# A change to a kernel

A Trainium2 kernel in raw Bass. Each change is traced through the code before it is run; then its result is given, and at the end why.

## The inputs

From the reference program:

~~~python
D_MODEL = 2048
BATCH = 1
SEQ = 512
DEPTH = 1
GRID_W = 64
CTX_LEN = 256
MLA_HEADS = 8
MLA_NOPE = 128
MLA_ROPE = 64
MLA_QK_DIM = MLA_NOPE + MLA_ROPE
MLA_V = 128
MLA_Q_RANK = 512
MLA_KV_RANK = 256
NA_HEADS = 8
NA_HEAD_DIM = 128
NA_KH = 8
NA_KW = 16
MLA_OUT = MLA_HEADS * MLA_V
NA_WIDTH = NA_HEADS * NA_HEAD_DIM
MIX_WIDTH = MLA_OUT + NA_WIDTH
IN_MLA = MLA_Q_RANK + MLA_KV_RANK + MLA_ROPE
IN_WIDTH = IN_MLA + 3 * NA_WIDTH
N_EXPERTS = 16
EC_CAPACITY_FACTOR = 2
D_EXPERT = 1024
ROPE_THETA = 10000.0
EPS = 1e-6
Q_BLOCK = 128
N_MOD = 6
MLA_SCALE = MLA_QK_DIM ** -0.5
NA_SCALE = NA_HEAD_DIM ** -0.5
kernel_name = "hybrid_mla_natten_ec_moe_dit"
_drawn_inputs = setup_inputs
def setup_inputs(seed: int = 0) -> dict:
    key = jax.random.key(seed)
    ks = jax.random.split(key, 32)
    f32 = jnp.float32
    D = D_MODEL
    def nrm(k, shape, scale):
        return jax.random.normal(k, shape, f32) * scale
    def gain(k, shape):
        return 1.0 + 0.02 * jax.random.normal(k, shape, f32)
    return {
        "x": nrm(ks[0], (BATCH, SEQ, D), 1.0),
        "c": nrm(ks[1], (BATCH, D), 1.0),
        "ctx": nrm(ks[2], (BATCH, CTX_LEN, D), 1.0),
        "c_ctx": nrm(ks[3], (D,), 1.0),
        "w_mod": nrm(ks[4], (DEPTH, D, N_MOD * D), 0.5 * D ** -0.5),
        "b_mod": nrm(ks[5], (DEPTH, N_MOD * D), 0.01),
        "g_norm1": gain(ks[6], (DEPTH, D)),
        "w_in": nrm(ks[7], (DEPTH, D, IN_WIDTH), D ** -0.5),
        "g_qa": gain(ks[8], (DEPTH, MLA_Q_RANK)),
        "w_qb": nrm(ks[9], (DEPTH, MLA_Q_RANK, MLA_HEADS * MLA_QK_DIM), MLA_Q_RANK ** -0.5),
        "g_kva": gain(ks[10], (DEPTH, MLA_KV_RANK)),
        "w_kvb": nrm(ks[11], (DEPTH, MLA_KV_RANK, MLA_HEADS * (MLA_NOPE + MLA_V)), MLA_KV_RANK ** -0.5),
        "g_q_mla": gain(ks[12], (DEPTH, MLA_QK_DIM)),
        "g_k_mla": gain(ks[13], (DEPTH, MLA_QK_DIM)),
        "g_q_na": gain(ks[14], (DEPTH, NA_HEAD_DIM)),
        "g_k_na": gain(ks[15], (DEPTH, NA_HEAD_DIM)),
        "rpb_na": nrm(ks[16], (DEPTH, NA_HEADS, 2 * NA_KH - 1, 2 * NA_KW - 1), 0.1),
        "g_out_mla": gain(ks[17], (DEPTH, MLA_OUT)),
        "g_out_na": gain(ks[18], (DEPTH, NA_WIDTH)),
        "w_out": nrm(ks[19], (DEPTH, MIX_WIDTH, D), MIX_WIDTH ** -0.5),
        "g_norm2": gain(ks[20], (DEPTH, D)),
        "w_router": nrm(ks[21], (DEPTH, D, N_EXPERTS), D ** -0.5),
        "w_gate": nrm(ks[22], (DEPTH, N_EXPERTS, D, D_EXPERT), D ** -0.5),
        "w_up": nrm(ks[23], (DEPTH, N_EXPERTS, D, D_EXPERT), D ** -0.5),
        "w_down": nrm(ks[24], (DEPTH, N_EXPERTS, D_EXPERT, D), D_EXPERT ** -0.5),
    }
def setup_inputs(seed=0):
    import zlib
    import numpy as np
    out = dict(_drawn_inputs(seed))
    spreads = {}
    factors = {'b_mod': 3.359,
     'g_norm1': 8.0,
     'g_qa': 8.0,
     'g_kva': 8.0,
     'g_q_mla': 8.0,
     'g_k_mla': 8.0,
     'g_q_na': 8.0,
     'g_k_na': 8.0,
     'rpb_na': 8.0,
     'g_out_mla': 8.0,
     'g_out_na': 8.0,
     'g_norm2': 8.0}
    for name, (base, spread) in spreads.items():
        noise = np.random.default_rng([zlib.crc32(name.encode()), seed]).standard_normal(out[name].shape)
        drawn = base * np.exp(spread * noise) if base else spread * noise
        out[name] = __import__('jax').numpy.asarray(drawn.astype(out[name].dtype))
    for name, factor in factors.items():
        out[name] = (out[name] * factor).astype(out[name].dtype)
    return out
~~~

## The kernel

This version passes the check below. Parts that the changes do not touch are left out, as marked.

~~~python
from contextlib import ExitStack
import numpy as np
import concourse.bass as bass
from concourse import mybir
F32 = mybir.dt.float32
F32R = mybir.dt.float32r
U32 = mybir.dt.uint32
ALU = mybir.AluOpType
ACT = mybir.ActivationFunctionType
AX = mybir.AxisListType
P = 128
D = 2048
KD = D // P
# ... lines 14 to 38 left out
NB = 512
MODB = D // NB
# ... lines 41 to 44 left out
RING = 7
# ... lines 46 to 50 left out
SLOT_AT = [4, 5, 0, 2, 6, 7, 1, 3, 8, 12]
# ... lines 52 to 87 left out
BLOCK_AT = [SLOTS.index((W_NA + 4 * b, 0)) for b in range(N_BLOCKS)]
def acc_at(s, lag):
    return LAST_OF.get(s - lag)
def turn_lag(n):
    return 5 if n < Q_ACC else 3
def turn_at(s, lag):
    for n in (acc_at(s, lag + 3), acc_at(s, lag + 5)):
        if n is not None and turn_lag(n) + lag == s - SLOT_OF[n]:
# ... lines 96 to 103 left out
MODS = 16
MOD_OPS = MODS * KD
MOD_LAG = 4
# ... lines 107 to 109 left out
def mod_schedule():
    total = sum(slot_time(s) for s in range(MOD_FIRST, MOD_LAST))
    done, at, plan = 0, 0.0, {}
    for s in range(MOD_FIRST, MOD_LAST):
        at += slot_time(s)
        upto = min(MOD_OPS, -int(-MOD_OPS * at // total))
        plan[s] = list(range(done, upto))
        done = upto
    assert done == MOD_OPS
    return plan
MOD_AT = mod_schedule()
MOD_SLOT = {j: s for s, js in MOD_AT.items() for j in js}
def mod_is_row(mb):
# ... lines 123 to 130 stand in the diff
FIRST_A = {1: 0, 2: 2, 3: 4, 5: 7}
FIRST_B = {1: 1, 2: 3, 3: 5, 4: 6, 5: 8, 6: 9}
FIRST_TURNS = {2: (0, 1), 3: (2, 3), 4: (4, 5), 5: (6,), 6: (7, 8), 7: (9,)}
PREP = LT + AT
SPLITS = 4
PADS = 4
EARLY = HEADS - 1
def attention_plan():
    plan = []
    for h in range(HEADS):
        g = h + 1
        proj_a, proj_b, turns_at = (FIRST_A, FIRST_B, FIRST_TURNS) if h == 0 else (PROJ_A, PROJ_B, TURNS)
        for u in range(UNITS):
# ... lines 144 to 174 left out
def first_prep(s):
    at = s - BLOCK_AT[5]
    if at < 0:
        return []
    steps = []
    if at % 2 == 0 and at // 2 < PREP:
        steps.append(("proj", 0, at // 2))
    i = (at - 3) // 2
    if at >= 3 and at % 2 == 1 and i < PREP:
        steps += [("norm", 0, i)] * (i >= LT) + [("prep_turn", 0, i)]
    return steps
def out_plan():
    plan, rows = [], 0
    for n in range(8 * LT):
        plan.append(("project", n // LT, n % LT))
        for lag, kind in ((1, "x1_turn"), (2, "route")):
            if n >= lag and (n - lag) // LT % 2 and n - lag < 8 * LT - LT:
                plan.append((kind, (n - lag) // LT // 2, (n - lag) % LT))
# ... lines 193 to 199 left out
class Arena:
    def __init__(self, tensor):
        self.tensor = tensor
    def take(self, at, *dims):
        at = int(at)
        n = int(np.prod(dims))
        flat = self.tensor[:, at:at + n]
        if len(dims) == 1:
            return flat
        names = "abc"[:len(dims)]
        sizes = dict(zip(names[1:], dims[1:]))
        return flat.rearrange(f"p ({' '.join(names)}) -> p {' '.join(names)}", **sizes)
def build_layer(nc, t, out):
    ctx = ExitStack()
    with ctx:
        def sb(name, shape, dt=F32):
            return ctx.enter_context(nc.sbuf_tensor(name, shape, dt))
# ... lines 217 to 222 left out
        modrow_d = dram("modrow_d", (2, D))
# ... lines 224 to 226 left out
        x1_d = [dram(f"x1_d{i}", (SEQ, HALF)) for i in range(2)]
        K = 256
        arena = Arena(sb("arena", [P, ARENA_KB * K]))
        arena_at = nc.sbuf_base - 4 * ARENA_KB * K
        def own(name, at, *dims, dt=F32R):
            return nc.alloc_sbuf_tensor_at(name, [P, *dims], dt, offset=arena_at + 4 * int(at))[:]
        xT = own("xT", 0, KD, TOK, dt=F32)
        h_lo = own("h_lo", 0, KD, TOK)
        h_hi = own("h_hi", 48 * K, KD, TOK)
        mod_a = [arena.take((96 + 8 * i) * K, KQ, NB) for i in range(MOD_RING)]
        sq = [own(f"sq{i}", (168.5 + 3 * i) * K, TOK, dt=F32) for i in range(2)]
        sqsum, rowsum = own("sqsum", 174.5 * K, TOK, dt=F32), arena.take(177.5 * K, TOK)
        diag = [arena.take(180.5 * K + i * P, P) for i in range(2)]
# ... lines 240 to 246 stand in the diff
        kpe_rot = arena.take(134 * K, AT, ROPE)
        norm_q = [arena.take((135.5 + 2 * i) * K, Q_RANK) for i in range(2)]
        norm_kv = [arena.take((139.5 + i) * K, KV_RANK) for i in range(2)]
        na_nrm = [arena.take((135.5 + 2 * i) * K, 4, NA_D) for i in range(2)]
        w_raw = [own(f"wr{i}", (144.5 + 8 * i) * K, KQ * NB, dt=F32) for i in range(3)]
        w_lo = [own(f"wl{i}", (144.5 + 8 * i) * K, KQ * NB) for i in range(3)]
        w_hi = [own(f"wh{i}", (168.5 + 8 * i) * K, KQ * NB) for i in range(2)]
        stage = [arena.take((184.5 + 2 * i) * K, NB) for i in range(3)]
        mix_hi = own("mix_hi", 0, KD, SEQ)
        mix_lo = own("mix_lo", 32 * K, KD, SEQ)
        wo_raw = [own(f"wor{i}", (64 + 32 * i) * K, KD // 2, NB, dt=F32) for i in range(2)]
        wo_lo = [own(f"wol{i}", (64 + 32 * i) * K, KD // 2, NB) for i in range(2)]
        wo_hi = [own(f"woh{i}", (80 + 32 * i) * K, KD // 2, NB) for i in range(2)]
# ... lines 260 to 291 left out
        acc = [arena.take((16 * SLOT_AT[RING - 1 + i // 2] + 8 * (i % 2)) * K, D) for i in range(LT)]
# ... lines 293 to 304 left out
        cst = sb("cst", [P, CONSTS])
        def const(name, *dims):
            at, n = CONST_AT[name]
            flat = cst[:, at:at + n]
            return flat if len(dims) < 2 else flat.rearrange("p (a b) -> p a b", b=dims[1])
        ident, sel = const("ident"), const("sel")
        cos2, sin2 = const("cos2", LT, ROPE), const("sin2", LT, ROPE)
        g1, g2, gqa, gkva, gq_b, gkt_b = (const(n) for n in ("g1", "g2", "gqa", "gkva", "gq_b", "gkt_b"))
        gk_nope, gqn, gkn, gout = (const(n) for n in ("gk_nope", "gqn", "gkn", "gout"))
        bcol, bcol2 = const("bcol"), const("bcol2")
        slot_no, token_no = const("slot_no"), const("token_no", LT, 2)
        ones = sb("ones", [P, P])
        ccol = sb("ccol", [P, 2, KD])
        cexp = sb("cexp", [P, 2, KD])
        csil = sb("csil", [P, KD, 32])
        memberT = nc.alloc_sbuf_tensor_at("memberT", [P, SEQ], F32R, offset=nc.sbuf_base - 4 * KD * 32)[:]
        modcol = sb("modcol", [P, 2 * KD, 2])
        mul1 = sb("mul1", [P, KD, 2])
        modcol2 = sb("modcol2", [P, 2 * KD])
        mul2 = sb("mul2", [P, KD])
        shift2 = modcol2[:, 0:KD]
# ... lines 326 to 332 stand in the diff
        rope_t = sb("rope_t", [P, 2, ROPE])
        kpe_eps = sb("kpe_eps", [P, AT])
        lbrow = sb("lbrow", [1, N_EXP])
        lbias = sb("lbias", [P, N_EXP])
        logits = sb("logits", [P, LT, N_EXP])
        probs_r = sb("probs_r", [P, LT, N_EXP])
        picked_t = logits
        slot_t = rope_t[:, 0, :].rearrange("p (a b) -> p a b", b=N_EXP)
        affT = brow
        topv = arena.take(158 * K, CAP)[0:N_EXP]
        g_now = st[:, 26:28]
        rows_idx = [st[:, a:a + 1].bitcast(U32) for a in (28, 24)]
        rows_rs = [st[:, a:a + 1] for a in (29, 25)]
# ... lines 346 to 354 left out
        o_ss = sb("o_ss", [P, UNITS, HEADS])
        e_ss = sb("e_ss", [P, LT, MODB])
# ... lines 357 to 362 left out
        MJ = ps("MJ", [P, 512])
# ... lines 364 to 367 left out
        def y_bank(n):
            return (MJ[:], TR[:])[n] if n < 2 else bank(n - 2)
# ... lines 370 to 373 left out
        M_JUNK = MJ[:, 256:256 + QK]
# ... lines 375 to 393 left out
        brow_in, mod_step, mc_full, mc_free, modrow_out = (sem(n) for n in ("brow_in", "mod_step", "mc_full", "mc_free", "modrow_out"))
# ... lines 395 to 457 left out
        def _(sp):
# ... lines 459 to 482 left out
            def load_mod(m):
                mb, kq = m // 4, m % 4
                if m >= 2:
                    sp.wait_ge(mod_step, 4 * (m - 1))
                if mod_is_row(mb) and kq == 0:
                    if mb == 0:
                        sp.wait_ge(filled, 4)
                    else:
                        before = mb - 1 if mod_is_row(mb - 1) else MODB - 1
                        sp.wait_ge(mod_step, KD * before + 1)
                    sp.dma_start(brow[0:1, :], t["b_mod"][:, bass.ts(2 * MODB + mb, NB)]).then_inc(brow_in, 16)
                sp.dma_start(mod_b[m % 2], mod_piece(2 * MODB + mb, kq)).then_inc(mb_in[m % 2], 16)
# ... lines 495 to 498 left out
            def load_na(g):
                s, a = na_in[g % 2], g % 2
                cols = slice(g * NA_D, (g + 1) * NA_D)
# ... lines 502 to 506 left out
                sp.dma_start(na_v[a][:, 1:1 + inner, :],
                             v_d[P - HALO:P - HALO + inner * P, cols].rearrange("(c p) d -> p c d", p=P)).then_inc(s, 16)
                sp.dma_start(na_v[a][0:HALO, 1 + inner, :], v_d[SEQ - HALO:SEQ, cols]).then_inc(s, 16)
                sp.dma_start(na_v[a][:, NA_CHUNKS - 2:NA_CHUNKS, :], v_d[SEQ:TOK, cols].rearrange("(c p) d -> p c d", p=P)).then_inc(s, 16)
            def load_w_out(p):
                sp.dma_start(wo_raw[p % 2], t["w_out"][p // 2, p % 2].rearrange("p (k n) -> p k n", n=NB)).then_inc(wo_in[p % 2], 16)
            load_mod(0)
            load_mod(1)
            load_w(5)
            for w in range(W_KV, NW):
                if w + 2 < NW:
                    load_w(w + 2)
                for m in range(2, 4 * MODS):
                    if SLOTS[MOD_SLOT[4 * (m - 2) + 3]][0] == w:
# ... lines 521 to 527 stand in the diff
            sp.wait_ge(tq_full, V_ACC)
            wait_spilled(sp, V_ACC - Q_ACC + AT)
            load_na(0)
            wait_used(sp, NW - 1)
            load_qkv(1)
            load_bias(1)
            load_w_out(0)
            wait_spilled(sp, N_ACC - Q_ACC)
            load_na(1)
            for g in range(2, HEADS):
                sp.wait_ge(mj_full, PREP * (g - 1))
                load_qkv(g)
                sp.wait_ge(pv_full, UNITS * (g - 1))
                load_bias(g)
                load_na(g)
            sp.wait_ge(mj_full, PREP * HEADS)
# ... lines 544 to 550 stand in the diff
            sp.dma_start(tri, t["tri"]).then_inc(router_in, 16)
            sp.wait_ge(ot_full, UNITS * HEADS)
            sp.wait_ge(o_free, UNITS * HEADS)
            sp.dma_start(x1[:], t["tokens"].rearrange("(t p) n -> p t n", p=P)).then_inc(xr_in, 16)
            def moe_load(n):
                sp.dma_start(moe_row[moe_slot(n)], moe_piece(n // PIECES, n % PIECES)).then_inc(moe_in[moe_slot(n)], 16)
            sp.wait_ge(tr_free, PREP * HEADS)
            moe_load(0)
            for p in range(2, 2 * MODB):
                sp.wait_ge(y_full, LT * (p - 1))
                load_w_out(p)
                if p >= 3 and p % 2:
                    nb = p // 2 - 1
                    cols = slice(nb * NB, (nb + 1) * NB)
# ... lines 565 to 577 left out
            for n in range(PRE, PAIRS * PIECES):
                before = n - PRE if n < PRE + WIDE else n - WIDE if n < PRE + WIDE + RING else n - RING
                sp.wait_ge(moe_used, before + 1)
                if n == PRE + WIDE:
                    sp.dma_start(gate2_b[:], modrow_d[1:2, :].partition_broadcast(P)).then_inc(gate2_in, 16)
                moe_load(n)
            for b in range(MODB):
                cols = slice(b * NB, (b + 1) * NB)
                for tile in range(LT):
                    sp.wait_ge(acc_done, 16 * (PAIRS - 1) + LT * b + tile + 1)
                    sp.dma_start(by_tokens(out[0], tile, cols), acc[tile][:, cols]).then_inc(out_done, 16)
            sp.wait_ge(out_done, 16 * MODB * LT)
        @block.tensor
        def _(pe):
            def mod_quarter(pos, kq):
# ... lines 593 to 596 left out
                for j in range(4):
                    mm = pe.matmul(MODBANK[pos % 2][32 * j:32 * j + 32, :], csil[:, 4 * kq + j, :], mod_a[n % MOD_RING][:, j, :],
                                   start=(kq == 0), stop=(kq == 3))
                mm.then_inc(ma_used, 1)
            def mod_columns(pos):
# ... lines 602 to 606 left out
                for i in range(4):
                    mm = pe.matmul(MJ[:, 2 * i:2 * i + 2], moda_sum[:, i * P:(i + 1) * P], sel[:], start=True, stop=True)
                mm.then_inc(ma_col, 1)
            def three_passes(dst, k, tile, w, j, n, first, last):
                rows = slice(tile * P, (tile + 1) * P)
                cols = slice(j * n, (j + 1) * n)
# ... lines 613 to 632 left out
            pe.matmul(RSTD_BANK, ones[:], sqsum[:, 0:SEQ], start=True, stop=True)
            pe.matmul(TR[:, 0:CTX], ones[:], sqsum[:, SEQ:TOK], start=True, stop=True).then_inc(ss_step, 1)
# ... lines 635 to 637 left out
            for tile in range(AT):
                mm = pe.matmul(MJ[:, 8 + tile:9 + tile], rowsum[0:1, tile * P:(tile + 1) * P], ones[0:1, 0:1], start=True, stop=True)
# ... lines 640 to 642 left out
            for tile in range(AT):
                pe.wait_ge(diag_set, tile + 1)
                dst = RSTD_BANK[:, tile * P:(tile + 1) * P] if tile < LT else TR[:, (tile - LT) * P:(tile - LT + 1) * P]
                pe.matmul(dst, ones[:], diag[tile % 2], start=True, stop=True).then_inc(rb_full, 1)
# ... lines 647 to 659 left out
                    qa_step(k + 1)
            qa_step(KD - 2)
            qa_step(KD - 1)
            def turn(n):
                pe.wait_ge(nrm_done, n + 1)
                if n:
                    pe.wait_ge(tq_free, n)
                if n < LT:
                    src = [norm_q[n % 2][:, i * P:(i + 1) * P] for i in range(4)]
                elif n < Q_ACC:
                    src = [norm_kv[n % 2][:, i * P:(i + 1) * P] for i in range(2)]
                else:
                    src = [na_nrm[n % 2][:, i, :] for i in range(4)]
# ... lines 673 to 687 stand in the diff
                if m:
                    pe.wait_ge(mj_taken, m)
                if i == 0:
# ... lines 691 to 697 stand in the diff
                                       start=(k == 0), stop=(k == Q_RANK // P - 1))
                else:
                    for k in range(KV_RANK // P):
                        mm = pe.matmul(MJ[:, 0:NOPE + VD], ckvT[:, k, (i - LT) * P:(i - LT + 1) * P], wkv[g % 2][:, k, :],
                                       start=(k == 0), stop=(k == KV_RANK // P - 1))
                mm.then_inc(mj_full, 1)
            def turn_prep(g, i):
                m = PREP * g + i
                if m:
                    pe.wait_ge(tr_free, m)
                else:
                    pe.wait_ge(tq_free, V_ACC)
                if i < LT:
# ... lines 711 to 713 left out
                pe.transpose(TR[:, 0:P], m_nrm[:, i % 3, 0:NOPE], ident[:])
                pe.transpose(TR[:, P:2 * P], m_nrm[:, i % 3, NOPE:NOPE + 2 * ROPE], ident[:]).then_inc(tr_full, 1)
            pe.wait_ge(ma_free, 2 * MODB)
            for s in range(S_FROM, S_TO):
# ... lines 718 to 725 left out
                        before = n - 6
                        if before < V_ACC:
                            pe.wait_ge(acc_free, before + 1)
                        else:
                            pe.wait_ge(v_free, before - V_ACC + 1)
                    cols = KV_N if w < W_NA else NB
                    for j in range(KQ):
                        k = 4 * (w % 4) + j
                        mm = three_passes(bank(n)[:, 0:cols], k, tile, w, j, cols, k == 0, k == KD - 1)
                    if w % 4 == 3:
                        mm.then_inc(acc_full, 1)
                    elif tile == tiles_of(w) - 1:
                        mm.then_inc(w_used, 1)
# ... lines 739 to 746 stand in the diff
                    elif kind == "prep_turn":
                        turn_prep(g, i)
            def scores(h, u):
                n, tile, a = UNITS * h + u, u // 2, h % 2
                cols = slice(tile * P, (tile + 1) * P)
                if u == 0:
                    pe.wait_ge(tr_free, PREP * (h + 1) - 1)
                    if h < 2:
                        pe.wait_ge(pads_set, PADS * (h + 1))
                if n < 2:
                    pe.wait_ge(v_free, N_ACC - V_ACC - (4, 3)[n])
                if u % 2 == 0:
                    if n >= 2:
# ... lines 760 to 764 left out
                    for part in range(2):
                        keys = slice(part * KEYS_2 // 2, (part + 1) * KEYS_2 // 2)
                        for c in range(2):
                            half = slice(c * ROPE, (c + 1) * ROPE)
# ... lines 769 to 778 left out
            def turn_probs(h, u):
# ... lines 780 to 786 left out
                for j in range(chunks):
                    mm = pe.transpose(dst[:, j * P:(j + 1) * P], src[:, j * P:(j + 1) * P], ident[:])
# ... lines 789 to 801 left out
            def turn_out(h, u):
                n = UNITS * h + u
                pe.wait_ge(o_set, n + 1)
                pe.transpose(OT[u % 2], o_sb[:, n % 2, :], ident[:]).then_inc(ot_full, 1)
            def project(p, tile, steps):
# ... lines 807 to 810 left out
                cols = slice(tile * P, (tile + 1) * P)
# ... lines 812 to 842 left out
            def turn_x1(nb, tile):
# ... lines 844 to 849 left out
                for i in range(4):
                    k = 4 * nb + i
                    mm = pe.transpose(TR[:, i * P:(i + 1) * P], x1[:, tile, k * P:(k + 1) * P], ident[:])
                mm.then_inc(xt_full, 1)
            def route(nb, tile):
# ... lines 855 to 860 left out
                for i in range(4):
                    k = 4 * nb + i
                    mm = pe.matmul(MJ[:, 0:N_EXP], x1T[r % 2][:, i, :], w_route[:, k, :], start=(i == 0), stop=(i == 3))
                mm.then_inc(lg_part, 1)
            def keep_clock(n):
                for i in range(n):
                    pe.matmul(TM[:, NB:NB + P], ident[:], ones[:], start=True, stop=True)
            def shift_part():
# ... lines 869 to 871 left out
                for k in range(KD):
                    mm = pe.matmul(MJ[0:1, 128:128 + N_EXP], shift2[:, k:k + 1], w_router[:, k, :], start=(k == 0), stop=(k == KD - 1))
                mm.then_inc(lb_full, 1)
            def spread_shift():
                pe.wait_ge(lb_set, 1)
                pe.matmul(MJ[:, 160:160 + N_EXP], ones[0:1, :], lbrow[:], start=True, stop=True).then_inc(lb_full, 1)
            def turn_aff(tile):
# ... lines 879 to 882 left out
                pe.transpose(AFF[tile % 2][0:N_EXP, 0:P], probs_r[:, tile, 0:N_EXP], ident[:]).then_inc(at_full, 1)
# ... lines 884 to 910 left out
            for tile in range(LT):
                mm = pe.transpose(SN[:, tile * N_EXP:(tile + 1) * N_EXP], picked[:, tile * P:(tile + 1) * P], ident[0:N_EXP, 0:N_EXP])
# ... lines 913 to 917 left out
            for i in range(LT):
                mm = pe.matmul(TN[:, i * N_EXP:LT * N_EXP], ones[:] if i else tri[:], flat[:, 0:(LT - i) * N_EXP],
# ... lines 920 to 922 left out
            def gather_first(k):
# ... lines 924 to 928 left out
                if k >= KD // 2:
                    if k == KD // 2:
                        pe.wait_ge(rows_set, 1)
                    at = (k - KD // 2) * P
                    pe.transpose((TR, MJ)[k % 2][:, 0:P], rows_0[:, at:at + P], ident[:]).then_inc(xt2_full, 1)
                    return
                for tile in range(LT):
                    mm = pe.matmul((TR, MJ)[k % 2][:, 0:P], x1[:, tile, k * P:(k + 1) * P], member[:, tile, :],
                                   start=(tile == 0), stop=(tile == LT - 1))
                mm.then_inc(xt2_full, 1)
            def gather(pair, q):
# ... lines 940 to 945 left out
                dst = (TR, MJ)[q % 2]
                if pair == 1:
                    if q == 0:
                        pe.wait_ge(rows_set, 2)
                    for i in range(4):
                        k = 4 * q + i
                        mm = pe.transpose(dst[:, i * P:(i + 1) * P], rows_1[:, k * P:(k + 1) * P], ident[:])
# ... lines 953 to 974 left out
            def turn_member(pair):
                pe.wait_ge(xt2_free, KD * (pair + 1))
                for tile in range(LT):
                    mm = pe.transpose(MJ[:, tile * P:(tile + 1) * P], member[:, tile, :], ident[:])
# ... lines 979 to 1004 left out
            def turn_act(pair):
# ... lines 1006 to 1008 left out
                for q in range(2):
# ... lines 1010 to 1012 left out
                    for i in range(4):
                        f = 4 * q + i
                        mm = pe.transpose(SN[:, i * P:(i + 1) * P] if q == 0 else TN[:, i * P:(i + 1) * P],
                                          act[:, f * P:(f + 1) * P], ident[:])
# ... lines 1017 to 1065 left out
        def _(sc):
# ... lines 1067 to 1144 left out
            def square_prep(g, i):
# ... lines 1146 to 1151 left out
                if i < LT:
                    c = 4 * (g % 2) + i
                    sc.activation(M_JUNK, MJ[:, 0:QK], ACT.Square, accum_out=q_ss[:, c:c + 1]).then_inc(mj_squared, 1)
                else:
                    sc.copy(m_v[g % 2][:, i - LT, :], MJ[:, NOPE:NOPE + VD])
                    sc.activation(M_JUNK[:, 0:NOPE], MJ[:, 0:NOPE], ACT.Square,
                                  accum_out=k_ss[:, i % 2:i % 2 + 1]).then_inc(mj_squared, 1)
            for s in range(S_FROM, S_TO):
                if 0 <= s < len(SLOTS):
                    w, tile = SLOTS[s]
                    if tile == 0 and w + 1 < NW:
                        high(w + 1)
                n = acc_at(s, 1)
                if n is not None and n < V_ACC:
                    squares(n)
                elif n is not None:
                    take_v(n)
# ... lines 1169 to 1179 stand in the diff
            def softmax_exp(h, u):
                n, tile = UNITS * h + u, u // 2
                sc.wait_ge(mx_done, n + 1)
                if n >= 2:
                    sc.wait_ge(t_full, n - 1)
                if u % 2 == 0:
                    c = 4 * (h % 2) + tile
                    sc.wait_ge(m_rsd, PREP * h + tile + 1)
                    sc.activation(probs_m.rearrange("p (a b) -> p a b", b=KEYS_2), SM_KEYS, ACT.Exp, bias=nmx[:, 0:1], scale=q_rs[:, c:c + 1],
                                  accum_out=lsum[:, n % 4:n % 4 + 1]).then_inc(exp_done, 1)
                else:
                    sc.activation(probs_n, biased, ACT.Exp, bias=nmx[:, 1:2], accum_out=lsum[:, n % 4:n % 4 + 1]).then_inc(exp_done, 1)
            def take_turned(h, u):
# ... lines 1193 to 1220 left out
            def high_w_out(p, c):
                two = slice(2 * c, 2 * c + 2)
# ... lines 1223 to 1250 left out
            def router_exp(tile):
                one = slice(tile % 2, tile % 2 + 1)
# ... lines 1253 to 1275 left out
            for pair in range(PAIRS):
# ... lines 1277 to 1282 left out
                sc.copy(memberT, MJ[:]).then_inc(mt_set, 1)
# ... lines 1284 to 1292 left out
        def _(po):
            po.memset(ones[:], 1.0).then_inc(filled, 1)
            po.memset(halves[:], -0.5).then_inc(filled, 1)
            po.memset(csil[:], 0.0).then_inc(filled, 1)
# ... lines 1297 to 1302 left out
            def rotate(dst, rows, tile, scratch, done, n0, twice=False):
# ... lines 1304 to 1311 left out
                return po.tensor_tensor(dst, turned, crossed, ALU.add)
            def roots(n):
# ... lines 1314 to 1316 left out
                one = slice(n % 2, n % 2 + 1)
                if n < LT:
                    po.tensor_scalar(qa_ms[:, one], qa_ss[:, one], 1.0 / Q_RANK, EPS, ALU.mult, ALU.add).then_inc(ms_done, 1)
                    po.wait_ge(ms_done, n + 1)
                    root(qa_ms[:, one], qa_rstd[:, one], rs_done)
                elif n < Q_ACC:
                    c, tile = 2 * (n % 2), n - LT
                    po.tensor_scalar(kpe_eps[:, tile:tile + 1], b_ss[:, c + 1:c + 2], 1.0 / QK, EPS, ALU.mult, ALU.add)
                    po.tensor_scalar(b_ms[:, one], b_ss[:, c:c + 1], 1.0 / KV_RANK, EPS, ALU.mult, ALU.add).then_inc(ms_done, 1)
                    po.wait_ge(ms_done, n + 1)
                    root(b_ms[:, one], b_rstd[:, one], rs_done)
                else:
                    four = slice(4 * (n % 2), 4 * (n % 2) + 4)
                    po.tensor_scalar(n_ms[:, four], n_ss[:, four], 1.0 / NA_D, EPS, ALU.mult, ALU.add).then_inc(ms_done, 1)
                    po.wait_ge(ms_done, n + 1)
                    root(n_ms[:, four], n_rs[:, four], rs_done, 4)
# ... lines 1333 to 1337 left out
            def root_prep(g, i):
                m = PREP * g + i
                po.wait_ge(mj_squared, m + 1)
                if i < LT:
                    one = slice(4 * (g % 2) + i, 4 * (g % 2) + i + 1)
                    po.tensor_scalar(q_ms[:, one], q_ss[:, one], 1.0 / QK, EPS, ALU.mult, ALU.add).then_inc(m_msd, 1)
# ... lines 1344 to 1354 left out
                else:
                    one = slice(i % 2, i % 2 + 1)
                    if g or i >= LT + 2:
                        po.wait_ge(m_nrmd, AT * g + max(i - LT - 1, 0))
                    po.tensor_scalar(k_ms[:, one], k_ss[:, one], 1.0 / QK, kpe_eps[:, i - LT:i - LT + 1], ALU.mult, ALU.add).then_inc(m_msd, 1)
# ... lines 1360 to 1370 left out
            for s in range(S_FROM, S_TO):
# ... lines 1372 to 1377 left out
                if s == BLOCK_AT[5] - 1:
                    po.wait_ge(tq_full, V_ACC)
                    po.wait_ge(mod_step, MOD_OPS)
# ... lines 1381 to 1390 left out
            po.tensor_scalar(g_ms, g_ss, 1.0 / (HEADS * VD), EPS, ALU.mult, ALU.add).then_inc(g_rsd, 1)
            po.wait_ge(g_rsd, 1)
            root(g_ms, g_rs, g_rsd, 2 * LT)
            for tile in range(LT):
                one = slice(tile, tile + 1)
                po.wait_ge(e_sumd, tile + 1)
                po.tensor_scalar(e_ms[:, one], e_sum[:, one], 1.0 / D, EPS, ALU.mult, ALU.add).then_inc(e_msd, 1)
# ... lines 1398 to 1409 left out
        def _(ve):
            ve.wait_ge(c_step, 1)
            ve.tensor_scalar(cexp[:], cexp[:], 1.0, None, ALU.add).then_inc(c_step, 1)
# ... lines 1413 to 1416 left out
            ve.tensor_tensor(csil[:, :, 0:2].rearrange("p k c -> p c k"), ccol[:], cexp[:], ALU.mult).then_inc(c_step, 1)
            for k in range(1, KD):
# ... lines 1419 to 1421 left out
                ve.tensor_tensor(sqsum, sqsum, sq[k % 2], ALU.add).then_inc(x_add, 1)
# ... lines 1423 to 1427 left out
            def mod_columns(pos):
                two = slice(MOD_K * pos, MOD_K * pos + MOD_K)
                ve.wait_ge(ma_col, pos + 1)
                ve.tensor_tensor(modcol.rearrange("p (s k) c -> p s k c", s=2)[:, :, two, :],
                                 MJ[:, 0:8].rearrange("p (s k c) -> p s k c", s=2, k=MOD_K),
                                 bcol.rearrange("p (s k) -> p s k", s=2)[:, :, two].unsqueeze(3).broadcast_to([P, 2, MOD_K, 2]),
                                 ALU.add).then_inc(ma_free, 1)
# ... lines 1435 to 1444 left out
            ve.tensor_scalar(x_ms, MJ[:, 8:8 + AT], 1.0 / D, EPS, ALU.mult, ALU.add).then_inc(ss_step, 1)
            ve.wait_ge(ss_step, 5)
            for tile in range(AT):
                if tile >= 2:
                    ve.wait_ge(rb_full, tile - 1)
                ve.tensor_scalar(diag[tile % 2], ident, x_rstd[:, tile:tile + 1], None, ALU.mult).then_inc(diag_set, 1)
# ... lines 1451 to 1455 left out
            def low_part(pos, c, i):
                k, (lo, hi) = MOD_K * pos + i, HALVES[c]
                ve.wait_ge(hi_set, 4 * pos + 2 * c + i + 1)
                ve.scalar_tensor_tensor(h_lo[:, k, lo:hi], xT[:, k, lo:hi], modcol[:, k, c:c + 1], h_hi[:, k, lo:hi].bitcast(F32),
                                        ALU.add, ALU.subtract).then_inc(lo_set, 1)
            for pos in range(2 * MODB):
                two = slice(MOD_K * pos, MOD_K * pos + MOD_K)
                scale = slice(KD + MOD_K * pos, KD + MOD_K * pos + MOD_K)
# ... lines 1464 to 1466 left out
                ve.scalar_tensor_tensor(mul1[:, two, :], modcol[:, scale, :], 1.0, g1[:, two].unsqueeze(2).broadcast_to([P, MOD_K, 2]),
                                        ALU.add, ALU.mult).then_inc(mul_set, 1)
# ... lines 1469 to 1483 left out
            def normed(n):
                one = slice(n % 2, n % 2 + 1)
# ... lines 1486 to 1489 left out
                    ve.tensor_scalar(norm_q[n % 2], bank(n), qa_rstd[:, one], None, ALU.mult).then_inc(nrm_done, 1)
                elif n < Q_ACC:
                    tile = n - LT
                    ve.wait_ge(ss_done, n + 1)
                    ve.tensor_tensor(kpe_rot[:, tile, :], bank(n)[:, KV_RANK:KV_N], gkt_b[:], ALU.mult).then_inc(kpe_g, 1)
                    ve.wait_ge(rs_done, n + 1)
                    ve.tensor_scalar(norm_kv[n % 2], bank(n)[:, 0:KV_RANK], b_rstd[:, one], None, ALU.mult).then_inc(nrm_done, 1)
                else:
                    ve.wait_ge(rs_done, n + 1)
                    four = n_rs[:, 4 * (n % 2):4 * (n % 2) + 4]
                    ve.tensor_tensor(na_nrm[n % 2], bank(n).rearrange("p (a b) -> p a b", b=P),
                                     four.unsqueeze(2).broadcast_to([P, 4, P]), ALU.mult).then_inc(nrm_done, 1)
                ve.wait_ge(nrm_done, n + 1)
                ve.engine_nop().then_inc(acc_free, 1)
            def mod_op(j):
                mb, k = j // KD, j % KD
                acc, c = modacc[mb % 2], csil[:, k, 0:1]
                piece, row = j // 4, mod_b[j // 4 % 2][:, k % 4, :]
# ... lines 1508 to 1515 stand in the diff
                    else:
                        ve.tensor_scalar(acc, row, c, None, ALU.mult).then_inc(mod_step, 1)
# ... lines 1518 to 1532 stand in the diff
                if i < LT:
                    ve.tensor_tensor(m_nrm[:, i % 3, 0:QK], MJ[:, 0:QK], gq_b[:], ALU.mult).then_inc(mj_taken, 1)
                else:
                    if g or i >= LT + 2:
                        ve.wait_ge(m_nrmd, AT * g + max(i - LT - 1, 0))
                    ve.tensor_copy(m_raw[:, i % 2, :], MJ[:, 0:NOPE]).then_inc(mj_taken, 1)
            def norm_prep(g, i):
                ve.wait_ge(m_rsd, PREP * g + i + 1)
                ve.wait_ge(mj_taken, PREP * g + i + 1)
                one = k_rs[:, i % 2:i % 2 + 1]
                ve.tensor_scalar(m_nrm[:, i % 3, 0:NOPE], m_raw[:, i % 2, :], one, None, ALU.mult)
                both = m_nrm[:, i % 3, NOPE:NOPE + 2 * ROPE].rearrange("p (a b) -> p a b", b=ROPE)
                ve.tensor_scalar(both, kpe_rot[:, i - LT, :].unsqueeze(1).broadcast_to([P, 2, ROPE]), one, None,
                                 ALU.mult).then_inc(m_nrmd, 1)
            def turned_prep(g, i):
                a = g % 2
                ve.wait_ge(tr_full, PREP * g + i + 1)
                if i < LT:
                    cols = slice(i * P, (i + 1) * P)
                    ve.tensor_copy(m_qT[a][:, cols], TR[:, 0:P])
                    ve.tensor_copy(m_q2T[a][:, cols], TR[:, P:2 * P]).then_inc(tr_free, 1)
                else:
                    cols = slice((i - LT) * P, (i - LT + 1) * P)
                    c, at = divmod((i - LT) * P, KEYS_2)
                    half = slice(c * ROPE, (c + 1) * ROPE)
                    ve.tensor_scalar(m_kT[a][:, cols], TR[:, 0:P], gk_nope[:, 0:1], None, ALU.mult)
                    ve.tensor_copy(m_k2T[a][half, at:at + P], TR[half, P:2 * P]).then_inc(tr_free, 1)
            ve.wait_ge(gains_set, 2)
            for s in range(S_FROM, S_TO):
                if 0 <= s < len(SLOTS):
                    w, tile = SLOTS[s]
                    if tile == 0 and w + 1 < NW:
                        low(w + 1)
                n = acc_at(s, 2)
                if n is not None and n < V_ACC:
# ... lines 1568 to 1575 stand in the diff
                    elif kind == "norm":
                        if i == LT:
                            ve.wait_ge(kpe_done, LT)
                        norm_prep(g, i)
                    elif kind == "prep_turn":
                        turned_prep(g, i)
            def row_max(h, u):
                n, tile = UNITS * h + u, u // 2
                ve.wait_ge(s_full, n + 1)
                if u % 2 == 0:
                    c = 4 * (h % 2) + tile
                    ve.tensor_reduce(mx[:, 0:1], SM_KEYS, AX.XY, ALU.max).then_inc(mx_part, 1)
                    ve.wait_ge(m_rsd, PREP * h + tile + 1)
                    ve.wait_ge(mx_part, 3 * (n // 2) + 1)
# ... lines 1590 to 1592 left out
                else:
# ... lines 1594 to 1596 left out
                    ve.tensor_tensor_reduce(biased[:, 0:WIN], SN[:, 0:WIN], bias_w[h % 2][:, tile, :], 1.0, NEG,
                                            ALU.add, ALU.max, mx[:, 1:2]).then_inc(mx_part, 1)
# ... lines 1599 to 1602 left out
            def take_turned(h, u):
                n = UNITS * h + u
                ve.wait_ge(exp_done, n + 1)
                one = slice(n % 4, n % 4 + 1)
# ... lines 1607 to 1616 left out
            def low_out(h, u):
                n, tile = UNITS * h + u, u // 2
                k, cols = (u % 2) * HEADS + h, slice(tile * P, (tile + 1) * P)
# ... lines 1620 to 1622 left out
            def low_w_out(p, c):
                two = slice(2 * c, 2 * c + 2)
# ... lines 1625 to 1643 left out
            ve.tensor_reduce(g_ss, o_ss[:], AX.X, ALU.add).then_inc(g_sum, 1)
            ve.wait_ge(m_rope, LT * HEADS)
            ve.scalar_tensor_tensor(mul2[:], modcol2[:, KD:2 * KD], 1.0, g2[:], ALU.add, ALU.mult).then_inc(route_set, 1)
# ... lines 1647 to 1652 left out
            def residual(p, tile):
                n, group, nb = LT * p + tile, p % 2, p // 2
                cols = slice(nb * NB, (nb + 1) * NB)
# ... lines 1656 to 1663 left out
                ve.tensor_tensor(x1[:, tile, cols], x1[:, tile, cols], gated[n % 2], ALU.add).then_inc(x1_add, 1)
            def take_logits(nb, tile):
                r = LT * nb + tile
                ve.wait_ge(lg_part, r + 1)
                if nb == 0:
                    ve.tensor_copy(logits[:, tile, :], MJ[:, 0:N_EXP]).then_inc(lg_take, 1)
                else:
                    ve.wait_ge(lg_take, r - LT + 1)
                    ve.tensor_tensor(logits[:, tile, :], logits[:, tile, :], MJ[:, 0:N_EXP], ALU.add).then_inc(lg_take, 1)
            def soft(tile):
                a = tile % 2
                one = slice(a, a + 1)
# ... lines 1676 to 1678 left out
                ve.scalar_tensor_tensor(logits[:, tile, :], logits[:, tile, :], e_rs[:, tile:tile + 1], lbias[:],
                                        ALU.mult, ALU.add).then_inc(lg_step, 1)
# ... lines 1681 to 1693 left out
            def square_sum(tile):
                ve.wait_ge(e_sqd, LT * (MODB - 1) + tile + 1)
                ve.tensor_reduce(e_sum[:, tile:tile + 1], e_ss[:, tile, :], AX.X, ALU.add).then_inc(e_sumd, 1)
            for kind, a, tile in OUT_PLAN:
                if kind == ("project" if a < 2 * MODB - 1 else "project_end"):
                    residual(a, tile)
                    if (a, tile) == (1, 0):
                        ve.wait_ge(lb_full, 1)
                        ve.tensor_copy(lbrow[:], MJ[0:1, 128:128 + N_EXP]).then_inc(lb_set, 1)
                    if (a, tile) == (1, 1):
                        ve.wait_ge(lb_full, 2)
                        ve.tensor_copy(lbias[:], MJ[:, 160:160 + N_EXP]).then_inc(lb_set, 1)
# ... lines 1706 to 1721 left out
            for r in range(CAP // 8):
                eight = slice(8 * r, 8 * r + 8)
# ... lines 1724 to 1757 left out
            def take_first(k):
                ve.wait_ge(xt2_full, k + 1)
                ve.tensor_scalar(xsT[:, k, :], (TR, MJ)[k % 2][:, 0:P], mul2[:, k:k + 1], shift2[:, k:k + 1],
                                 ALU.mult, ALU.add).then_inc(xt2_free, 1)
            def take_xsT(pair, q):
                ve.wait_ge(xt2_full, KD + 4 * (pair - 1) + q + 1)
                src = (TR, MJ)[q % 2]
                for i in range(4):
                    k = 4 * q + i
                    ve.tensor_scalar(xsT[:, k, :], src[:, i * P:(i + 1) * P], mul2[:, k:k + 1], shift2[:, k:k + 1],
                                     ALU.mult, ALU.add).then_inc(xt2_free, 1)
            def take_rows(pair):
                ve.wait_ge(ix_full, pair + 1)
                for e in range(2):
                    rows = slice(64 * e, 64 * e + CAP)
# ... lines 1773 to 1781 left out
            def accumulate(pair, b, lo, hi):
                cols = slice(b * NB, (b + 1) * NB)
                for tile in range(lo, hi):
                    m = 16 * pair + LT * b + tile
                    src, dst = (SN, TN)[m % 2][:], acc[tile][:, cols]
                    ve.wait_ge(add_full, m + 1)
                    if pair == 0:
# ... lines 1789 to 1791 left out
                        ve.scalar_tensor_tensor(dst, x1[:, tile, cols], e_inv[:, tile:tile + 1], src, ALU.mult, ALU.add).then_inc(acc_done, 1)
                    else:
                        ve.wait_ge(acc_done, m - 15)
                        ve.tensor_tensor(dst, dst, src, ALU.add).then_inc(acc_done, 1)
# ... lines 1796 to 1807 left out
            for pair in range(PAIRS):
# ... lines 1809 to 1813 left out
                for b in range(2):
                    ve.wait_ge(silu_done, 2 * pair + b + 1)
                    cols = slice(b * NB, (b + 1) * NB)
# ... lines 1817 to 1847 left out
CONST_SIZES = (("ident", P), ("cos2", LT * ROPE), ("sin2", LT * ROPE), ("sel", 2), ("g1", KD), ("g2", KD), ("gqa", Q_RANK // P),
               ("gkva", KV_RANK // P), ("gq_b", QK), ("gkt_b", ROPE), ("gk_nope", 1), ("gqn", 1), ("gkn", 1), ("gout", KD),
               ("bcol", 2 * KD), ("bcol2", 2 * KD), ("slot_no", CAP), ("token_no", 2 * LT))
CONSTS = sum(n for _, n in CONST_SIZES)
CONST_AT = {}
for _name, _n in CONST_SIZES:
    CONST_AT[_name] = (sum(n for _, n in CONST_SIZES[:len(CONST_AT)]), _n)
COLUMN_ORDER = np.arange(SEQ).reshape(ROWS, GRID_W).T.reshape(-1)
def shape_constants():
# ... lines 1857 to 1864 left out
    return {
        "ident": np.eye(P, dtype=np.float32),
# ... lines 1867 to 1890 left out
def laid_out(inputs):
# ... lines 1892 to 1896 left out
    consts = shape_constants() | {
# ... lines 1898 to 1901 left out
        "bcol": columns(g["b_mod"][:2 * D]), "bcol2": columns(g["b_mod"][3 * D:5 * D]),
# ... lines 1903 to 1909 left out
    return {
        "tokens": x,
        "tri": np.triu(np.ones((P, P), dtype=np.float32)),
# ... lines 1913 to 1937 left out
~~~

## The check

Each version is built for the chip and then run in the instruction-level simulator with its race detector on. The run must end, and the outputs must be finite and agree with the reference within bounds. A version can fail by a data race, a semaphore race, a deadlock, NaN or inf, wrong values, a read of memory that it has not written, or a refusal by the build. The simulator fills memory that was never written with NaN and refuses most reads of bytes that still belong to an earlier tile. The race detector takes semaphore waits and drains, with what follows from them, as order. Queue order serves between TensorE's matmuls and transposes, except in the row-tile case below; on another engine it does not order a compute instruction's write after an earlier compute instruction's read, whatever the distance. It also counts as data races, when nothing orders them, two engines on one PSUM bank and 32-partition quadrant, reads included; two matmuls from different row tiles of one tiling mode into one bank and quadrant; and two Pool instructions in which different Q7 cores both read or both write the same 16 partitions, the cores being counted from each operand's start partition. A wait on an engine's compute instruction covers its earlier compute instructions. Most reads of SBUF or PSUM bytes last written under another tensor's name are refused, padding included.

## Change 1, to the kernel above

~~~diff
--- before.py
+++ after.py
@@ -123,8 +123,15 @@
     return mb < MODB or mb >= 3 * MODB
 def mod_rows_before(mb):
     return sum(mod_is_row(i) for i in range(mb))
-def mods_ended(s, lag):
-    return [mb for mb in range(MODS) if MOD_SLOT[KD * mb + KD - 1] + lag == s]
+MOD_GROUP = 4
+GROUPS = MODS // MOD_GROUP
+def group_is_row(q):
+    return mod_is_row(MOD_GROUP * q)
+def mod_sums_at(q):
+    return sum(1 if group_is_row(i) else 2 for i in range(q + 1)) - (not group_is_row(q))
+MOD_SUMS = mod_sums_at(GROUPS - 1)
+def groups_ended(s, lag):
+    return [q for q in range(GROUPS) if MOD_SLOT[KD * MOD_GROUP * (q + 1) - 1] + lag == s]
 PROJ_A = {1: 1, 3: 4, 5: 7}
 PROJ_B = {0: 0, 1: 2, 2: 3, 3: 5, 4: 6, 5: 8, 6: 9}
 TURNS = {1: (0,), 2: (1, 2), 3: (3,), 4: (4, 5), 5: (6,), 6: (7, 8), 7: (9,)}
@@ -240,7 +247,7 @@
         moda_sum = arena.take(184.5 * K, NB)
         rstd_b = own("rstd_b", 190.5 * K, TOK, dt=F32)
         mod_b = [arena.take((96 + 8 * i) * K, KQ, NB) for i in range(2)]
-        modacc = [arena.take((112 + 2 * i) * K, NB) for i in range(2)]
+        modacc = [arena.take((112 + 2 * i) * K, NB) for i in range(2)] + [arena.take((193.5 + 2 * i) * K, NB) for i in range(6)]
         junk_b = arena.take(116 * K, NB)
         cqT = arena.take(120 * K, Q_RANK // P, SEQ)
         ckvT = arena.take(128 * K, KV_RANK // P, TOK)
@@ -326,7 +333,7 @@
         halves = sb("halves", [P, 8])
         brow = sb("brow", [P, NB])
         member = brow[:].rearrange("p (t s) -> p t s", s=P)
-        modrow = sb("modrow", [1, NB])
+        modrow = sb("modrow", [P, NB])
         w_router = const("cos2", KD, N_EXP)
         w_route = const("sin2", KD, N_EXP)
         st = sb("st", [P, 128])
@@ -521,7 +528,7 @@
                         load_mod(m)
                 if w == W_NA + 4 * 5 - 1:
                     sp.wait_ge(mod_step, MOD_OPS)
-                    sp.wait_ge(mc_full, MODS)
+                    sp.wait_ge(mc_full, MOD_SUMS)
                     load_qkv(0)
             sp.wait_ge(ss_done, V_ACC)
             load_bias(0)
@@ -544,7 +551,7 @@
             sp.wait_ge(m_nrmd, AT * HEADS)
             sp.wait_ge(pv_full, UNITS * (HEADS - 1))
             load_w_out(1)
-            sp.wait_ge(modrow_out, 16 * 2 * MODB)
+            sp.wait_ge(modrow_out, 16 * 2)
             sp.dma_start(gate1_b[:], modrow_d[0:1, :].partition_broadcast(P)).then_inc(gate1_in, 16)
             sp.wait_ge(m_rope, LT * HEADS)
             sp.dma_start(w_router, t["w_router"].rearrange("p (k e) -> p k e", e=N_EXP)).then_inc(router_in, 16)
@@ -673,15 +680,17 @@
                 for i, block_in in enumerate(src):
                     mm = pe.transpose(TR[:, i * P:(i + 1) * P], block_in, ident[:])
                 mm.then_inc(tq_full, 1)
-            def combine(mb):
-                pe.wait_ge(mod_step, KD * (mb + 1))
-                if mb:
-                    pe.wait_ge(mc_free, mb)
-                if mod_is_row(mb):
-                    mm = pe.matmul(MJ[0:1, :], ones[:, 0:1], modacc[mb % 2], start=True, stop=True)
-                else:
-                    for i in range(4):
-                        mm = pe.matmul(MJ[:, 2 * i:2 * i + 2], modacc[mb % 2][:, i * P:(i + 1) * P], ones[:, 0:2], start=True, stop=True)
+            def combine(q):
+                pe.wait_ge(mod_step, KD * MOD_GROUP * (q + 1))
+                if q:
+                    pe.wait_ge(mc_free, mod_sums_at(q) - 1)
+                for j in range(MOD_GROUP):
+                    mm = pe.matmul(MJ[32 * j:32 * j + 32, :], ones[:, 0:32], modacc[(MOD_GROUP * q + j) % len(modacc)], start=True, stop=True)
+                mm.then_inc(mc_full, 1)
+            def turn_sums(q):
+                pe.wait_ge(mc_free, mod_sums_at(q))
+                for i in range(4):
+                    mm = pe.transpose(MJ[:, i * P:(i + 1) * P], modrow[:, i * P:(i + 1) * P], ident[:])
                 mm.then_inc(mc_full, 1)
             def project_prep(g, i):
                 m = PREP * g + i
@@ -691,7 +700,7 @@
                     pe.wait_ge(qkv_in[g % 2], 16 * (g // 2 + 1))
                     if g == 0:
                         pe.wait_ge(tq_free, Q_ACC)
-                        pe.wait_ge(mc_free, MODS)
+                        pe.wait_ge(mc_free, MOD_SUMS)
                 if i < LT:
                     for k in range(Q_RANK // P):
                         mm = pe.matmul(MJ[:, 0:QK], cqT[:, k, i * P:(i + 1) * P], wq[g % 2][:, k, :],
@@ -739,8 +748,11 @@
                 n = turn_at(s, 0)
                 if n is not None and n < V_ACC:
                     turn(n)
-                for mb in mods_ended(s, MOD_LAG):
-                    combine(mb)
+                for q in groups_ended(s, MOD_LAG):
+                    combine(q)
+                for q in groups_ended(s, MOD_LAG + 4):
+                    if not group_is_row(q):
+                        turn_sums(q)
                 for kind, g, i in first_prep(s):
                     if kind == "proj":
                         project_prep(g, i)
@@ -1169,11 +1181,11 @@
                 n = turn_at(s, 1)
                 if n is not None and n < V_ACC:
                     turned(n)
-                for mb in mods_ended(s, MOD_LAG + 2):
-                    if mod_is_row(mb):
-                        sc.wait_ge(mc_free, mb + 1)
-                        r = mod_rows_before(mb)
-                        sc.dma_start(modrow_d.rearrange("a (b n) -> (a b) n", n=NB)[r:r + 1, :], modrow[:]).then_inc(modrow_out, 16)
+                for q in groups_ended(s, MOD_LAG + 2):
+                    if group_is_row(q):
+                        sc.wait_ge(mc_free, mod_sums_at(q))
+                        r = mod_rows_before(MOD_GROUP * q)
+                        sc.dma_start(modrow_d.rearrange("a (b n) -> (a b) n", n=NB)[r:r + MOD_GROUP, :], modrow[0:P:P // MOD_GROUP, :]).then_inc(modrow_out, 16)
                 for kind, g, i in first_prep(s):
                     if kind == "proj":
                         square_prep(g, i)
@@ -1508,8 +1520,8 @@
                 if k % 4 == 0:
                     ve.wait_ge(mb_in[piece % 2], 16 * (piece // 2 + 1))
                 if k == 0:
-                    if mb >= 2:
-                        ve.wait_ge(mc_full, mb - 1)
+                    if mb >= len(modacc):
+                        ve.wait_ge(mc_full, mod_sums_at((mb - len(modacc)) // MOD_GROUP))
                     if mod_is_row(mb):
                         ve.wait_ge(brow_in, 16 * (mod_rows_before(mb) + 1))
                         ve.scalar_tensor_tensor(acc, row, c, brow[:], ALU.mult, ALU.add).then_inc(mod_step, 1)
@@ -1518,15 +1530,19 @@
                 else:
                     ve.wait_ge(mod_step, j)
                     ve.scalar_tensor_tensor(acc, row, c, acc, ALU.mult, ALU.add).then_inc(mod_step, 1)
-            def take_combined(mb):
-                ve.wait_ge(mc_full, mb + 1)
-                if mod_is_row(mb):
-                    if mod_rows_before(mb):
-                        ve.wait_ge(modrow_out, 16 * mod_rows_before(mb))
-                    ve.tensor_copy(modrow[:], MJ[0:1, :]).then_inc(mc_free, 1)
-                else:
-                    four = slice(4 * (mb - MODB), 4 * (mb - MODB) + 4)
-                    ve.tensor_tensor(modcol2[:, four], MJ[:, 0:8:2], bcol2[:, four], ALU.add).then_inc(mc_free, 1)
+            def take_sums(q):
+                ve.wait_ge(mc_full, mod_sums_at(q))
+                rows_out = sum(group_is_row(i) for i in range(q))
+                if rows_out:
+                    ve.wait_ge(modrow_out, 16 * rows_out)
+                ve.tensor_copy(modrow[:], MJ[:]).then_inc(mc_free, 1)
+            def take_turned_sums(q):
+                ve.wait_ge(mc_full, mod_sums_at(q) + 1)
+                at = MOD_GROUP * (MOD_GROUP * q - MODB)
+                blocks = slice(at, at + 4 * MOD_GROUP)
+                ve.tensor_tensor(modcol2[:, blocks].rearrange("p (j i) -> p j i", i=4),
+                                 MJ[:].rearrange("p (i j r) -> p j i r", j=MOD_GROUP, r=P // MOD_GROUP)[:, :, :, 0],
+                                 bcol2[:, blocks].rearrange("p (j i) -> p j i", i=4), ALU.add).then_inc(mc_free, 1)
             def take_prep(g, i):
                 m = PREP * g + i
                 ve.wait_ge(mj_squared, m + 1)
@@ -1568,8 +1584,11 @@
                     normed(n)
                 for j in MOD_AT.get(s, ()):
                     mod_op(j)
-                for mb in mods_ended(s, MOD_LAG + 1):
-                    take_combined(mb)
+                for q in groups_ended(s, MOD_LAG + 1):
+                    take_sums(q)
+                for q in groups_ended(s, MOD_LAG + 5):
+                    if not group_is_row(q):
+                        take_turned_sums(q)
                 for kind, g, i in first_prep(s):
                     if kind == "proj":
                         take_prep(g, i)
~~~

### Trace

1. Diff, in order.
 - Helpers: `mods_ended` is replaced by groups of four, with `mod_sums_at` and `MOD_SUMS`.
 - Arena: `modacc` grows from 2 tiles to 8. The six new ones start at 193.5 KiB, 2 KiB apart.
 - `modrow` becomes `[P, NB]`.
 - sync: the `mc_full` wait goes from `MODS` to `MOD_SUMS`; the `modrow_out` wait becomes `16 * 2`.
 - tensor: `combine(q)` issues four matmuls into the quadrants of MJ; `turn_sums(q)` issues four transposes into MJ. The `mc_free` wait in `project_prep` changes.
 - scalar: one DMA of four rows per row group, with source `modrow[0:P:P // MOD_GROUP, :]`.
 - vector: the reuse wait in `mod_op` changes; `take_sums` and `take_turned_sums` replace `take_combined`; the slot loops follow.

2. Counts. D = 2048 and NB = 512 give MODB = 4. Rows are mb < 4 or mb >= 12, so groups 0 and 3 are rows and groups 1 and 2 are columns. `mod_sums_at` gives 1, 2, 4, 6. `mc_full` goes 1 (q0), 2 and 3 (q1), 4 and 5 (q2), 6 (q3), so `MOD_SUMS` = 6. `mc_free` follows the same numbers. `combine(q)` waits `mc_free >= mod_sums_at(q) - 1`, i.e. 1, 3, 5 for q = 1, 2, 3: the previous group's last evacuation. `turn_sums` waits `mc_free >= mod_sums_at(q)`, i.e. 2 and 4, after `modrow` has been written. The counts agree.

3. PSUM in `combine`. Each matmul has K = 128 and 32 output partitions starting at 0, 32, 64 or 96. Does one `start=True` clear another's result? The Trainium skill's PSUM page confines the clear to the bank and the quadrants written, and it clears bits, not data. All four use the same row range and different column tiles, so the row-tile collision rule is not met. 512 fp32 columns fill exactly one bank.

4. Transposes and column order. `modrow` is [128, 512], with all 32 rows of quadrant j holding the sum for block 4q+j. Transpose i puts column i*128+p of row 32j+r at MJ[p, i*128+32j+r]. `take_turned_sums` takes r = 0 and orders by (j, i), matching modcol2 index 4*(mb-4)+i. For q = 1, `at` = 0 and blocks are 0 to 16; for q = 2, `at` = 16 and blocks are 16 to 32. Both are right.

5. `modrow` reuse and DMA. The scalar DMA for q = 0 waits `mc_free >= 1`. It reads partitions 0, 32, 64, 96 through dim 0 and writes rows 0 to 3 of the 8-row view; q = 3 writes rows 4 to 7. `take_sums(1)` waits `modrow_out >= 16` before overwriting. `take_sums(2)` overwrites after q1's transposes, covered because `take_turned_sums(1)` waited `mc_full >= 3` earlier on the same engine. The final sync wait is 32, two DMAs. The size does not grow: `[1, NB]` already reserved 2 KiB on every partition.

6. Arena space. `rstd_b` starts at 190.5 KiB and holds TOK = 768 fp32 = 3 KiB, ending at 193.5. The new tiles run to 205.5 KiB. `ARENA_KB` and lines 260 to 291 are left out, so neither the bound nor the neighbours there can be formed.

7. Which accumulator does `mod_op` write? The hunk at -1508 starts with `if k % 4 == 0:`. The lines just above are printed and lie in no hunk: `def mod_op(j)`, then `mb, k = j // KD, j % KD`, then `acc, c = modacc[mb % 2], csil[:, k, 0:1]`. The line offset is +12 both after the -1169 hunk and at -1508, so nothing between them changed. The writer still alternates over two tiles.

8. The reader uses `modacc[(MOD_GROUP * q + j) % len(modacc)]`, i.e. tiles 0, 1, 2, 3 for q = 0 and 4, 5, 6, 7 for q = 1. By hand: mb = 0 and 2 go to modacc[0]; mb = 1 and 3 go to modacc[1]. mb = 2 with k = 0 overwrites mb = 0's sum before any combine has run. No printed write reaches modacc[2] to modacc[7].

9. Order between writer and reader. `combine(0)` waits `mod_step >= 64`, the end of mb = 3. The vector engine goes on to op 64 (mb = 4, k = 0), which writes modacc[0]. Its only reuse wait is `if mb >= len(modacc)`, i.e. mb >= 8, so mb = 4 to 7 run with no `mc_full` wait; the removed wait was `mc_full >= mb - 1` for mb >= 2.

10. Could another wait close that? The tensor engine's `acc_free` and weight waits can place some early vector writes before its reads. For the later ops to follow the read, the vector engine must wait on `combine(0)`, on a later matmul or transpose, or on work ordered after one of these. `take_sums(0)` does wait `mc_full >= 1`, but comes in slot `MOD_LAG + 1`, after the `mod_op` loop of that slot; the ops of the preceding slots carry no such wait. For the tensor engine to be ordered after all of those ops, it would have to wait beyond 64 on `mod_step`, and the printed line stops at 64. The read of modacc[0] is thus unordered with mb = 4's chain.

11. The same `combine(0)` next reads modacc[2] and modacc[3] at 193.5 and 195.5 KiB. The printed startup layout puts nothing there, so these are probably unwritten bytes. That is a second symptom of the same omission, reached by the third matmul (j = 2), after the j = 0 read.

12. Weighing. The index in `mod_op` no longer matches the ring of eight, so failure is practically certain. The earliest symptom is the conflict on modacc[0] between the first matmul of `combine(0)` and the vector writes of ops 64 onward. The unwritten read in modacc[2] follows two matmuls later and is the main alternative, should the simulator stop there before the race is reported. The forecast is a data race.

Verdict before the run: it fails with a data race (chance of passing: 2 in 100).

### Result

The version failed with a data race.

~~~text
RaceCondition: Single-core race (core 0)
READ(arena) without proper synchronization with prior op WRITE(arena) which is DVE instruction #235, but this READ is only synchronized with DVE instructions through #233.
Prior Instruction I-13125 : DVE TensorScalarPtr wait:S[mod_step]>=69 out=[dt.float32@arena_set+28672:[[53248, 128], [1, 512]]] in=[dt.float32@arena_set+27136:[[53248, 128], [1, 512]], dt.float32@csil_set+160:[[512, 128], [1, 1]], dt.float32@arena_set+28672:[[53248, 128], [1, 512]]] op0=AluOpType.mult reverse0=False op1=AluOpType.add reverse1=False apply_transpose=False is_tensor_scalar_addr=False is_scalar_tensor_tensor=True is_tensor_tensor_scan=False negate_second_output=False  update:S[mod_step]++1
Current Instruction I-1961 :  PE Matmult wait:S[mod_step]>=64 out=[dt.float32@MJ_set:[[512, 32], [1, 512]]] in=[dt.float32@arena_set+28672:[[53248, 128], [1, 512]], dt.float32@ones_set:[[128, 128], [1, 32]]] start_tensor_calc=True stop_tensor_calc=True tile_size=(128, 32) tile_position=(0, 0) 
~~~

## Trying a fix

Steps 7 to 9 found it. Offset 28672 in the message is 112 KiB, `modacc[0]`; the DVE write waiting `mod_step` >= 69 is op 69 (mb = 4, k = 5), and the PE read waiting 64 is `combine(0)`. `mod_op` needs the ring-of-eight index.

~~~diff
--- before.py
+++ after.py
@@ -1516,5 +1516,5 @@
             def mod_op(j):
                 mb, k = j // KD, j % KD
-                acc, c = modacc[mb % 2], csil[:, k, 0:1]
+                acc, c = modacc[mb % len(modacc)], csil[:, k, 0:1]
                 piece, row = j // 4, mod_b[j // 4 % 2][:, k % 4, :]
                 if k % 4 == 0:
~~~

Blocks 0 to 3 now fill tiles 0 to 3 and blocks 4 to 7 fill tiles 4 to 7; blocks 8 and 12 start behind `mc_full` >= 1 and 2, after the combines that read those tiles. The message's row step of 53248 floats makes the arena 208 KiB, so 205.5 KiB fits. The main risk is a left-out neighbour above 193.5 KiB that is live during these slots. A pass is likely. Chance of passing: 86 in 100.

The patched version passed the check.

The patched version passed: this bears out the writer's index as the cause and the arena space, on which step 6 and the forecast were unsure. It was not run on a chip. The patch cures the fault, since each sum of a group now has its own tile until it is combined. It adds no wait and gives up no part of the change. No other printed place needs mending.

## Why change 1 failed

A ring's writer and reader have to use the same index, and the wait before a tile is reused has to cover the last read of that tile. Before the change, `if mb >= 2:` with `mc_full >= mb - 1` guarded the two tiles.

A chip would be harmed (not run): by the code, mb = 2 overwrites mb = 0's sum before `combine(0)` in any timing. The ordering rule comes from the check's description.

The trace in hindsight. The forecast of a data race was right, and steps 7 to 9 decided it. Step 10 is false in part: to be ordered after the later ops the tensor engine "would have to wait beyond 64 on `mod_step`". The message shows order through #233, just short of op 69's #235, beside a `mod_step` wait of 64, so other waits order it too. Step 10's "unordered with mb = 4's chain" and step 12's "ops 64 onward" are likewise too wide: op 69 is the write named, and most earlier ones are likely covered. Step 11's unwritten read of tiles 2 and 3 was not reported; the patched version writes those tiles.

To carry over. When the length of a ring of buffers or its indexing changes, compare the index in the writer, the reader and the reuse wait, including a writer line that the diff leaves untouched.
